# A change to a kernel

A Trainium2 kernel in raw Bass. Each change is traced through the code before it is run; then its result is given, and at the end why.

## The inputs

From the reference program:

~~~python
D_MODEL = 1024
BATCH = 1
SEQ = 512
DEPTH = 2
HEAD_DIM = 64
MLA_HEADS = 8
MLA_NOPE = 64
MLA_ROPE = 32
MLA_V = 64
MLA_Q_LORA = 384
MLA_KV_LORA = 256
ROPE_THETA = 10000.0
SWA_HEADS = 8
SWA_KV_HEADS = 2
SWA_WINDOW = 128
REL_BUCKETS = 32
REL_MAX_DIST = 128
FOX_HEADS = 16
D_FF = 4 * D_MODEL
D_PLE = 256
BLOCK_Q = 128
DN_ALPHA = (2 * DEPTH) ** 0.25
DN_BETA = (8 * DEPTH) ** -0.25
NORM_EPS = 1e-5
NEG_INF = -1e30
N_EVEN = (DEPTH + 1) // 2
N_ODD = DEPTH // 2
EVEN_SPLIT = (MLA_Q_LORA, MLA_KV_LORA, MLA_ROPE, SWA_HEADS * HEAD_DIM,
              SWA_KV_HEADS * HEAD_DIM, SWA_KV_HEADS * HEAD_DIM)
EVEN_IN = MLA_Q_LORA + MLA_KV_LORA + MLA_ROPE + (SWA_HEADS + 2 * SWA_KV_HEADS) * HEAD_DIM
EVEN_MIX = MLA_HEADS * MLA_V + SWA_HEADS * HEAD_DIM
ODD_SPLIT = (FOX_HEADS * HEAD_DIM, FOX_HEADS * HEAD_DIM, FOX_HEADS * HEAD_DIM, FOX_HEADS)
ODD_IN = 3 * FOX_HEADS * HEAD_DIM + FOX_HEADS
ODD_MIX = FOX_HEADS * HEAD_DIM
DEPTH_2 = 1
GLA_HEADS = 4
GLA_DK = 64
def setup_inputs(seed=0):
    out = dict(first_inputs(seed))
    for name, value in second_inputs(seed + 1).items():
        if name != "x":
            out[name + "_2"] = value
    return out
def setup_inputs(seed=0):
    import zlib
    import numpy as np
    out = dict(_drawn_inputs(seed))
    spreads = {}
    factors = {'ev_q_norm': 8.0,
     'ev_kv_norm': 8.0,
     'ev_sinks': 32.602,
     'ple_b_gate': 7.487,
     'b_gate_2': 8.0,
     'gla_norm_g_2': 7.882,
     'norm2_g_2': 4.797,
     'norm_f_g_2': 22.575,
     'rel_bias': 3.003}
    for name, (base, spread) in spreads.items():
        noise = np.random.default_rng([zlib.crc32(name.encode()), seed]).standard_normal(out[name].shape)
        drawn = base * np.exp(spread * noise) if base else spread * noise
        out[name] = __import__('jax').numpy.asarray(drawn.astype(out[name].dtype))
    for name, factor in factors.items():
        out[name] = (out[name] * factor).astype(out[name].dtype)
    return out
~~~

## The kernel

This version passes the check below. Parts that the changes do not touch are left out, as marked.

~~~python
from contextlib import ExitStack
import numpy as np
import concourse.bass as bass
from concourse import mybir
F32 = mybir.dt.float32
F32R = mybir.dt.float32r
ALU = mybir.AluOpType
ACT = mybir.ActivationFunctionType
P = 128
S = 512
T = S // P
D = 1024
KD = D // P
# ... lines 14 to 21 left out
HD = 64
MLA_H, SWA_H, FOX_H = 8, 8, 16
# ... lines 24 to 26 left out
BUCKETS, MAX_DIST, WINDOW = 32, 128, 128
D_FF, D_FF2 = 4096, 2816
HT_TILES = D_FF // P
PLE_K = 2
# ... lines 31 to 36 stand in the diff
          ("fox", 24), ("out1", 8), ("up1", 32), ("down1", 32), ("ple1", 10),
          ("gla", 24), ("out2", 8), ("ffn", 44), ("down2", 22)]
FIRST, CHUNKS = {}, 0
for _name, _n in STAGES:
# ... lines 41 to 44 left out
CAUSAL_S = [(0, 0), (2, 0), (0, 128), (1, 0)]
WINDOW_S = [(0, 0), (0, 128), (1, 0), (1, 256)]
# ... lines 47 to 87 left out
        self.engine, self.sem, self.n, self.extra = engine, sem, 0, 0
# ... lines 89 to 111 left out
def program(nc, d, out):
    ctx = ExitStack()
    with ctx:
        def sb(name, shape, dt=F32, at=ctx):
            return at.enter_context(nc.sbuf_tensor(name, shape, dt))
        def sem(name):
            return ctx.enter_context(nc.semaphore(name))
        X = sb("X", [P, T, D])
        XTH = sb("XTH", [P, KD, S], F32R)
        XTL = sb("XTL", [P, KD, S], F32R)
# ... lines 122 to 124 left out
        IDENT = sb("IDENT", [P, P])
        MASKROW = sb("MASKROW", [P, S])
        CHUNKTRI = sb("CHUNKTRI", [P, P])
        IDENT_R = sb("IDENT_R", [P, P], F32R)
        TRI_R = sb("TRI_R", [P, P], F32R)
        CHUNKTRI_R = sb("CHUNKTRI_R", [P, P], F32R)
        IDLE = sb("IDLE", [P, P], F32R)
        ZERO = sb("ZERO", [P, P], F32R)
        SPARE = sb("SPARE", [P, 64])
        EPS = sb("EPS", [P, 2])
        GAINS = sb("GAINS", [P, 7, KD])
        BIASES = sb("BIASES", [P, 4, KD])
        ONE = sb("ONE", [P, 1])
        MV = sb("MV", [P, T, 2])
        STD = sb("STD", [P, T])
        RSTD = sb("RSTD", [P, T])
# ... lines 141 to 144 left out
        PS = ctx.enter_context(nc.psum_tensor("PS", [P, 8, S], F32))
        PSF = PS[:, :, :].rearrange("p b n -> p (b n)")
# ... lines 147 to 159 left out
        ROPET = sb("ROPET", [P, S], at=prepare)
        prepare.close()
        gates = ExitStack()
        STEPS = sb("STEPS", [P, 7 * P], at=gates)
# ... lines 164 to 170 stand in the diff
        LF = sb("LF", [P, T * RANK], at=gates)
        gates.close()
        attend = ExitStack()
        AQH = sb("AQH", [P, 2, S], F32R, at=attend)
# ... lines 175 to 181 left out
        first = ExitStack()
# ... lines 183 to 204 left out
        CC_ROWS = sb("CC_ROWS", [RANK, S], at=second)
        CTOK = sb("CTOK", [P, T, RANK], at=second)
# ... lines 207 to 215 left out
        YN = HT[:, 16:24, :].rearrange("p (t k) n -> p t (k n)", t=T)
# ... lines 217 to 225 left out
        third = ExitStack()
# ... lines 227 to 231 left out
        OT = sb("OT", [P, T, 512], at=third)
        CW = sb("CW", [P, T, 3], at=third)
        U = sb("U", [P, T, S + 2], at=third)
# ... lines 235 to 242 stand in the diff
        KK = sb("KK", [P, 2, S], at=third)
        QIH = sb("QIH", [P, 2, P], F32R, at=third)
        QIL = sb("QIL", [P, 2, P], F32R, at=third)
# ... lines 246 to 273 left out
        TWH = sb("TWH", [P, KD, P], F32R, at=narrow)
        TWL = sb("TWL", [P, KD, P], F32R, at=narrow)
# ... lines 276 to 279 left out
        def key_lo(h, n=1):
            return (XTH if h < T else XTL)[:, T + h % T:T + h % T + n, :]
# ... lines 282 to 344 left out
        gates_logit = sem("fgate_logits")
        gates_ln = sem("fgate_ln")
        gates_z = sem("fgate_z")
        gates_log = sem("fgate_log")
        gates_sum = sem("fgate_sums")
        gates_rows = sem("fgate_rows")
# ... lines 351 to 370 left out
        gla_small = sem("gla_small")
        gla_prep = sem("gla_prep")
# ... lines 373 to 404 left out
        def _(sp):
# ... lines 406 to 415 left out
            def load_row(h):
# ... lines 417 to 420 left out
                src = d["gate_rows"][h - FOX0:h - FOX0 + 1, :].to_broadcast([P, S])
                sp.dma_start(BC[:, h % 2, :], src).then_inc(bc_landed[h % 2], 16)
# ... lines 423 to 435 left out
        def _(pool):
# ... lines 437 to 449 left out
            def stage(hi, lo, src, done):
                own(pool.tensor_scalar(hi, src, 1.0, 1.0, ALU.mult, ALU.mult))
                pool.tensor_tensor(lo, src, hi.bitcast(F32), ALU.subtract).then_inc(done, 1)
# ... lines 453 to 471 left out
            for half, (here, done) in enumerate(((half_landed, half_lo), (landed[0], lo_split))):
# ... lines 473 to 476 left out
                pool.tensor_tensor(WL[:, 0, w], RW[:, 0, w], WH[:, 0, w].bitcast(F32),
                                   ALU.subtract).then_inc(done, 1)
# ... lines 479 to 549 left out
        def _(pe):
            def mm(o, a, b, start, stop):
                return pe.matmul(o, a, b, start=start, stop=stop)
# ... lines 553 to 559 left out
            def mm3(o, ah, al, bh, bl, start, stop):
                mm(o, ah, bh, start, False)
                mm(o, ah, bl, False, False)
                return mm(o, al, bh, False, stop)
# ... lines 564 to 594 left out
            def features(c, bank, r=0, freed=None, steps=None):
                columns, k_tiles = (0, P, 2 * P, 3 * P), KD
                for k in range(k_tiles):
                    cc, u = c + k // 2, UNIT * (k % 2)
                    if k % 2 == 0:
                        chunk(cc, r)
                    for m, col in enumerate(columns):
                        if freed is not None and k == 0:
                            pe.wait_ge(mix_out, freed + m + 1)
                        w = slice(u + col, u + col + P)
                        x = mm3(PS[:, bank + m, :], WH[:, cc % WS, w], WL[:, cc % WS, w],
                                XTH[:, k, :], XTL[:, k, :], k == 0, k == k_tiles - 1)
                    if k % 2:
                        x.then_inc(chunk_used, 1)
                        if steps:
                            for step, t in steps[k // 2]:
                                step(t)
# ... lines 612 to 672 left out
            def qk(h):
# ... lines 674 to 682 left out
                rows = slice(a, a + (96 if kind == "mla" else HD))
                for step, (i, _) in enumerate(block_order(kind)):
                    k0 = max(0, i - 1) * P if kind == "swa" else 0
                    n = (i + 1) * P - k0
                    bank, col = (WINDOW_S if kind == "swa" else CAUSAL_S)[i]
# ... lines 688 to 696 left out
                    elif step % 2:
                        for j, _ in CAUSAL_ORDER[step - 1:step + 1]:
                            bank, col = CAUSAL_S[j]
# ... lines 700 to 719 left out
            def pv(h):
                window = kind_of(h) == "swa"
                s, v, bank = h % 2, h // 2 % 2, 6 + h % 2
# ... lines 723 to 760 left out
            def turn_tile(b, t):
# ... lines 762 to 772 left out
                src = YN[:, t, :] if kind == "rms" else X[:, t, :]
# ... lines 774 to 811 left out
            def hidden(c, groups, g0):
                def one(g, r):
                    if g >= 2:
                        pe.wait_ge(relued, g0 + g - 1 + 2 * r)
                    features(c + 4 * g, 4 * (g % 2), 8 * r)
# ... lines 817 to 840 left out
            def embed_tile(c, layer, half, t):
# ... lines 842 to 848 left out
                for k in range(PLE_K):
                    w = slice(UNIT * k, UNIT * (k + 1))
                    x = mm3(PS[:, t, :], EH[:, k, ts], EL[:, k, ts],
# ... lines 852 to 856 left out
            def gate_half(c, b=None, freed=None):
                def one(k, t):
                    ts, w = slice(t * P, (t + 1) * P), slice(UNIT * (k % 2), UNIT * (k % 2 + 1))
                    cc = (c + k // 2) % WS
                    return mm3(PS[:, 4 + t, :], XTH[:, k, ts], XTL[:, k, ts], WH[:, cc, w], WL[:, cc, w],
# ... lines 862 to 898 left out
            def biases(n):
# ... lines 900 to 904 left out
                for e in range(2):
                    h = 2 * n + e
                    x = mm(PS[:, 6 + e, 0:3 * P], REL[:, h:h + 1].to_broadcast([BUCKETS + 1, P]),
# ... lines 908 to 912 left out
            def opening(k, a, b, first):
                u = UNIT * (k % 2)
                for t in range(T):
                    ts = slice(t * P, (t + 1) * P)
                    mm(PS[:, 4 + t, 0:Q_LORA], a[:, k, ts], b[:, k // 2, u:u + Q_LORA], first, False)
                w = slice(u + Q_LORA, u + UNIT)
                return mm(PS[:, 0, :], b[:, k // 2, w], a[:, k, :], first, False)
            for ks in ((0,), (1,), (2, 3)):
                for k in ks:
                    pe.wait_ge(xt_hi, (1, 2, 3, 3)[k])
                    pe.wait_ge(hi_split, (1, 2, 4, 4)[k])
                    opening(k, XTH, WH, k == 0)
                for k in ks:
# ... lines 926 to 929 left out
                    opening(k, XTH, WL, False)
                for k in ks:
                    pe.wait_ge(xt_ready, k + 1)
                    x = opening(k, XTL, WH, False)
                if k % 2:
                    x.then_inc(chunk_used, 1)
            for k in range(4, KD):
# ... lines 937 to 940 left out
                for t in range(T):
                    ts = slice(t * P, (t + 1) * P)
                    mm3(PS[:, 4 + t, 0:Q_LORA], XTH[:, k, ts], XTL[:, k, ts],
                        WH[:, cc % WS, u:u + Q_LORA], WL[:, cc % WS, u:u + Q_LORA], k == 0, k == KD - 1)
                w = slice(u + Q_LORA, u + UNIT)
                x = mm3(PS[:, 0, :], WH[:, cc % WS, w], WL[:, cc % WS, w], XTH[:, k, :], XTL[:, k, :],
# ... lines 947 to 950 left out
            for k in range(KD):
# ... lines 952 to 954 left out
                for t in range(T):
# ... lines 956 to 958 left out
                    mm3(PS[:, 1 + t, 0:384], XTH[:, k, ts], XTL[:, k, ts],
# ... lines 960 to 963 left out
                x = mm3(PS[:, 5, :], WH[:, cc % WS, w], WL[:, cc % WS, w], XTH[:, k, :], XTL[:, k, :],
# ... lines 965 to 969 left out
            def turn_latent(n):
                f = LATENTS[n]
                for t in range(T):
                    x = pe.transpose(PS[:, 2 + n, t * P:(t + 1) * P], CQ[:, t, f * P:(f + 1) * P], IDENT[:, :])
                x.then_inc(lat_turned, 1)
            for k in range(KD):
# ... lines 976 to 978 left out
                for m in (2, 0, 1, 3) if k == 0 else range(4):
# ... lines 980 to 984 left out
                    x = mm3(PS[:, (6 + m) % 8, :], WH[:, cc % WS, w], WL[:, cc % WS, w],
                            XTH[:, k, :], XTL[:, k, :], k == 0, k == KD - 1)
# ... lines 987 to 995 left out
            for k in range(2):
                for m in (2, 3, 0, 1):
# ... lines 998 to 1000 left out
                    x = mm3(PS[:, m, :], WH[:, FIRST["kn"] % WS, w], WL[:, FIRST["kn"] % WS, w],
# ... lines 1002 to 1006 left out
            def late_piece(n):
# ... lines 1008 to 1010 left out
                for m in range(4):
                    w = slice(u + P * m, u + P * (m + 1))
                    if n in (3, 4):
                        k, ts = n - 3, slice(P * m, P * (m + 1))
                        x = mm3(PS[:, m, :], CTH[:, 3 + k, ts], CTL[:, 3 + k, ts],
                                WH[:, cc % WS, u:u + UNIT], WL[:, cc % WS, u:u + UNIT], k == 0, k == 1)
                    else:
                        k = n if n < 3 else n - 5
                        x = mm3(PS[:, 4 + m, :], WH[:, cc % WS, w], WL[:, cc % WS, w],
# ... lines 1020 to 1045 left out
                hidden(FIRST[name_up], groups, g0)
                down(FIRST[name_down], k_tiles, groups, g0, k0)
            block_end(0, "out0", "up0", "down0", 8, 0, 32, 0)
            boundary(1, FIRST["ple0"], lambda t: embed_tile(FIRST["ple0"], 0, 0, t))
# ... lines 1050 to 1083 stand in the diff
            tokens(chunk0 + 16, 0)
            pe.wait_ge(evac, 10)
            def first_scores(h):
                pe.wait_ge(evac, E_FOX - 1)
                qk(h)
            tokens(chunk0 + 20, 4, steps=[[], [(first_scores, FOX0)], [(qk, FOX0 + 1)], []])
            attend(FOX0)
            block_end(3, "out1", "up1", "down1", 8, 8, 32, 32)
            boundary(4, FIRST["ple1"], lambda t: embed_tile(FIRST["ple1"], 1, 0, t))
            embedding(FIRST["ple1"], 1, 4)
            c = FIRST["gla"]
            boundary(5, c)
# ... lines 1096 to 1109 stand in the diff
            pe.wait_ge(gla_prep, 3)
            tokens(c + 8, 0)
            pe.wait_ge(evac, 14)
            pe.wait_ge(gla_prep, 4)
            for f in range(2):
                for t in range(T):
                    o = PS[:, 4 + f, t * P:(t + 1) * P]
                    mm(o, GLH[:, t, f * P:(f + 1) * P], CHUNKTRI_R[:, :], True, False)
                    x = mm(o, GLL[:, t, f * P:(f + 1) * P], CHUNKTRI_R[:, :], False, True)
            x.then_inc(gla_small, 1)
            def score(t):
# ... lines 1121 to 1125 left out
                for h in range(GLA_H):
                    rows, p = slice(DK * (h % 2), DK * (h % 2 + 1)), h // 2
                    mm3(PS[:, 4 + h % 2, P * p:P * (p + 1)], KIH[rows, p, :], KIL[rows, p, :],
                        QIH[rows, p, :], QIL[rows, p, :], True, True)
                if t == 0:
                    pe.wait_ge(gla_keys, 1)
                for p in range(2):
                    x = pe.transpose(PS[:, 5, P * (p + 2):P * (p + 3)], KK[:, p, t * P:(t + 1) * P], IDENT[:, :])
                x.then_inc(gla_scored, 1)
            def key_values(t):
# ... lines 1136 to 1138 left out
                for e in range(2):
                    rows = slice(GCH * e, GCH * (e + 1))
                    for p in range(2):
                        w = slice(2 * DV * p, 2 * DV * (p + 1))
                        x = mm3(PS[:, 6 + e, w], KTH[rows, P * p:P * (p + 1)], KTL[rows, P * p:P * (p + 1)],
                                VH[rows, t, w], VL[rows, t, w], True, True)
                x.then_inc(gla_kv, 1)
            def output(t):
                pe.wait_ge(gla_states, t + 1)
                pe.wait_ge(gla_parts, t + 1)
                for p in range(2):
                    w = slice(2 * DV * p, 2 * DV * (p + 1))
                    for e in range(2):
                        mm3(PS[:, 6, w], QEH[:, e, p, :], QEL[:, e, p, :],
                            STH[:, e, p, :], STL[:, e, p, :], e == 0, False)
                    for h in (2 * p, 2 * p + 1):
                        w = slice(DV * h, DV * (h + 1))
                        x = mm3(PS[:, 6, w], SMH[:, w], SML[:, w], VH[:, t, w], VL[:, t, w],
                                False, h % 2 == 1)
                x.then_inc(gla_out, 1)
            def turn_output(t):
# ... lines 1160 to 1164 left out
                for f in range(GLA_H):
                    x = pe.transpose(PS[:, turned_bank(t), f * P:(f + 1) * P], OT[:, t, f * P:(f + 1) * P], IDENT[:, :])
                x.then_inc(out_turned, 1)
            s, v, o, f = score, key_values, output, turn_output
            features(c + 12, 0, freed=0, steps=[[], [(s, 0)], [(v, 0)], [(o, 0), (s, 1)]])
            features(c + 16, 0, freed=4, steps=[[(v, 1)], [(o, 1), (s, 2)], [(f, 0), (v, 2)],
                                                [(o, 2), (s, 3)]])
            features(c + 20, 0, freed=8, steps=[[(f, 1), (v, 3)], [(o, 3)], [(f, 2)], []])
# ... lines 1173 to 1187 left out
            for k in (4, 5):
                pe.wait_ge(conv_lo, k - 3)
                wide(c + k, 0, XTH[:, k, :], XTL[:, k, :], False)
            pe.wait_ge(conv_lo, 4)
            wide_end(c + 6, *((XTH[:, k, :], XTL[:, k, :]) for k in (6, 7)))
# ... lines 1193 to 1196 left out
        def _(ve):
            own = Order(ve, ve_own)
            M, A, SUB, MAX, MIN = ALU.mult, ALU.add, ALU.subtract, ALU.max, ALU.min
            def spread(ap, n, at=1):
                shape = list(ap.shape)
                return ap.unsqueeze(at).to_broadcast(shape[:at] + [n] + shape[at:])
# ... lines 1203 to 1206 left out
            for k in range(2):
                ve.wait_ge(xt_hi, k + 1)
                ve.tensor_tensor(XTL[:, k, :], XS[:, k, :], XTH[:, k, :].bitcast(F32), SUB).then_inc(xt_ready, 1)
            for j in range(1, 4):
                w = slice(2 * j, 2 * j + 2)
                ve.wait_ge(xt_hi, j + 2)
                ve.tensor_tensor(XTL[:, w, :], XS[:, w, :], XTH[:, w, :].bitcast(F32), SUB).then_inc(xt_ready, 2)
            ve.wait_ge(const_landed, CONST_ALL)
            ve.tensor_copy(IDENT_R[:, :], IDENT[:, :])
            ve.tensor_copy(TRI_R[:, :], TRI)
            ve.tensor_copy(CHUNKTRI_R[:, :], CHUNKTRI[:, :])
            ve.tensor_scalar(NSINK[:, :], SINK[:, :], -1.0, None, M).then_inc(consts_made, 1)
            ve.wait_ge(chunk_used, FIRST["ckv"])
            ve.tensor_copy(CQ[:, 0, 0:Q_LORA], PS[:, 4, 0:Q_LORA]).then_inc(bank_out, 1)
# ... lines 1221 to 1239 left out
            ve.tensor_tensor(ROT[HD:96, 2, :], ROT[HD:96, 0, :], ROT[HD:96, 1, :], A).then_inc(k_rotated, 1)
# ... lines 1241 to 1247 left out
            ve.tensor_tensor(CMV[:, :, 1], CMV[:, :, 0], CMV[:, :, 1], A).then_inc(lat_sq, 1)
# ... lines 1249 to 1254 left out
            for n, f in enumerate(LATENTS):
# ... lines 1256 to 1260 left out
                ve.scalar_tensor_tensor(CTL[:, f, :], PS[:, 2 + n, :], GAIN[:, f:f + 1],
                                        CTH[:, f, :].bitcast(F32), M, SUB).then_inc(lat_lo, 1)
            ve.wait_ge(k_turned_hi, 1)
            ve.tensor_tensor(key_lo(0)[HD:96, 0, :], ROT[HD:96, 2, :], KMH[HD:96, 0, :].bitcast(F32),
                             SUB).then_inc(k_turned_lo, 1)
            for e in range(2):
                ve.wait_ge(plain_out, 1 + e)
                for m in range(0, T, 2):
                    h = 2 * m + e
                    ve.tensor_tensor(key_lo(h, 3)[0:HD, 0::2, :], PS[HD * e:HD * (e + 1), m:m + 2, :],
                                     KMH[0:HD, h:h + 3:2, :].bitcast(F32), SUB).then_inc(keys_lo, 1)
# ... lines 1272 to 1274 left out
            def rope(h, n, done):
# ... lines 1276 to 1278 left out
                ve.scalar_tensor_tensor(QM[HD:96, hs, :], PS[HD:96, b, :], -MLA_SCALE, spread(rope_k, n),
                                        M, M).then_inc(done, 1)
                own.settled()
            def rope_sum(h, n):
                q = QM[HD:96, h:h + n, :]
                return ve.tensor_tensor(q, q, turned_part(h, n), A)
# ... lines 1285 to 1291 left out
            ve.tensor_tensor(AQL[0:96, 0, :], QM[0:96, 0, :], AQH[0:96, 0, :].bitcast(F32),
                             SUB).then_inc(first_staged, 1)
            rope_sum(2, 2).then_inc(queries_summed, 1)
            ve.wait_ge(queries_summed, 1)
            def sums(h):
                kind, s = kind_of(h), h % prob_slots(h)
                ve.wait_ge(expd, 4 * (h + 1))
                if kind == "swa":
                    ve.wait_ge(sunk, h - 7)
                    own(ve.tensor_tensor(SM[:, s, :], SM[:, s, :], ES[:, s, :], A))
                ve.reciprocal(SM[:, s, :], SM[:, s, :]).then_inc(summed, 1)
            def mask(h):
# ... lines 1304 to 1310 left out
                for i, in_bank in block_order(kind):
                    n = min(i + 1, 2) * P if kind == "swa" else (i + 1) * P
                    at = (WINDOW_AT if kind == "swa" else CAUSAL_AT)[i]
                    bank, col = (WINDOW_S if kind == "swa" else CAUSAL_S)[i]
# ... lines 1315 to 1323 left out
                    x = ve.tensor_tensor_reduce(out=probs(h)[:, at:at + n], in0=PS[:, bank, col:col + n],
                                                in1=other, scale=1.0, scalar=init, op0=A, op1=MIN,
                                                accum_out=MN[:, s, i:i + 1])
                    x.then_inc(masked, 1)
            def exp_bias(h):
                if h >= FOX0:
# ... lines 1330 to 1333 left out
                    own(ve.tensor_tensor(nb, mn, cq, SUB))
                    ve.tensor_tensor(nb, nb, cq, A).then_inc(biased, 1)
            def probs_lo(h):
                n = 896 if kind_of(h) == "swa" else 1280
                ve.wait_ge(pt_hi, h + 1)
                ve.tensor_tensor(PTL[:, h % 2, 0:n], PSF[:, turned_col(h):turned_col(h) + n],
                                 PTH[:, h % 2, 0:n].bitcast(F32), SUB).then_inc(pt_lo, 1)
            def out_lo(h):
                rows, tile = slice(HD * (h % 2), HD * (h % 2 + 1)), out_tile(h)
                ve.wait_ge(o_hi, h + 1)
                ve.tensor_tensor(XTL[rows, tile, :], PS[rows, 6 + h % 2, :],
                                 XTH[rows, tile, :].bitcast(F32), SUB).then_inc(o_lo, 1)
# ... lines 1346 to 1380 left out
            def affine(n, t):
# ... lines 1382 to 1386 left out
                ve.tensor_tensor(X[:, t, :], X[:, t, :], G[:, 1, :], A).then_inc(y_ready, 1)
            def boundary(b, end, embedding_layer=None):
                add, kind, n = BOUND[b]
                layer = kind == "layer"
                def residual(t):
                    if add:
# ... lines 1393 to 1397 left out
                        if layer:
                            sums = PSF[:, D * t:D * (t + 1)]
                            own(ve.scalar_tensor_tensor(sums, X[:, t, :], a, sums, M, A,
# ... lines 1401 to 1403 left out
                        else:
                            ve.scalar_tensor_tensor(X[:, t, :], X[:, t, :], a, PSF[:, D * t:D * (t + 1)],
                                                    M, A).then_inc(var_ready, 1)
# ... lines 1407 to 1410 left out
                def normed_tile(t):
                    x, scale_t, done = X[:, t, :], RSTD[:, t:t + 1], last_centred if t == T - 1 else centred
                    if layer:
                        ve.tensor_scalar(x, PSF[:, D * t:D * (t + 1)], MV[:, t, 0:1], scale_t,
                                         A, M).then_inc(done, 1)
                    elif b < 7:
                        ve.wait_ge(var_ready, 4 * n + t + 1)
                        ve.tensor_scalar(YN[:, t, :], x, scale_t, None, M).then_inc(done, 1)
# ... lines 1419 to 1424 left out
                if embedding_layer is not None:
                    ve.wait_ge(emb_hi, embedding_layer + 1)
                    ve.tensor_tensor(EL[:, :, :], ER[:, :, :], EH[:, :, :].bitcast(F32), SUB).then_inc(emb_ready, 1)
                def split(k, ts=slice(0, S)):
                    y = YT[:, k, ts]
                    if k == 0 and layer:
                        own(ve.tensor_scalar(y, y, GAINS[:, n, 0:1], BIASES[:, n, 0:1], M, A))
                    elif k == 0 and kind:
                        own(ve.tensor_scalar(y, y, GAINS[:, n, 0:1], None, M))
                    if k < SPLIT_K or not kind:
                        own(ve.tensor_copy(XTH[:, k, ts], y))
                    ve.tensor_tensor(XTL[:, k, ts], y, XTH[:, k, ts].bitcast(F32), SUB).then_inc(xt_ready, 1)
# ... lines 1437 to 1494 left out
            def gated_hidden(c, r0):
                def one(g, bank, r):
                    ve.wait_ge(gated, g + 1 + 2 * r)
                    h = HT[:, bass.ds(2 * g + 4 * r, 2), :]
                    ve.tensor_tensor(h, PS[:, bank + 2:bank + 4, :], GT[:, :, :], M).then_inc(relued, 1)
# ... lines 1500 to 1509 left out
            def split_tile(k, r=0):
                h = HT[:, k + 2 * r, :]
                own(ve.tensor_copy(HSH[:, k % 2, :], h))
                ve.tensor_tensor(HSL[:, k % 2, :], h, HSH[:, k % 2, :].bitcast(F32), SUB).then_inc(hs_ready, 1)
# ... lines 1514 to 1521 left out
            def add_embedding(t, w, n, layer, half):
                ve.wait_ge(emb_x, n + t + 1)
                if not half:
                    return ve.tensor_tensor(X[:, t, w], X[:, t, w], SG[:, t, :], A)
                ve.tensor_tensor(X[:, t, w], X[:, t, w], PS[:, t, :], A).then_inc(var_ready if layer else y_ready, 1)
# ... lines 1527 to 1531 left out
            def embedding(c, layer, b):
                for half in range(2):
                    w = slice(UNIT * half, UNIT * (half + 1))
                    n = 8 * layer + 4 * half
                    for t in range(T):
# ... lines 1537 to 1540 left out
                        ve.tensor_tensor(SG[:, t, :], PS[:, 4 + t, :], BG[:, w], A).then_inc(emb_z, 1)
# ... lines 1542 to 1562 left out
            boundary(0, FIRST["up0"])
            hidden(FIRST["up0"], 0)
            split_hidden(FIRST["down0"], 32)
# ... lines 1566 to 1583 stand in the diff
                                 spread(BF[:, :], T), A))
            ve.scalar_tensor_tensor(LA[:, :], LZ[:, :], -1.0, LZ[:, :], M, MAX).then_inc(gates_z, 1)
            ve.wait_ge(gates_ln, 1)
            ve.scalar_tensor_tensor(LF[:, :], LZ[:, :], 0.0, LA[:, :], MIN, SUB).then_inc(gates_log, 1)
            ve.wait_ge(chunk_used, c + 8)
# ... lines 1589 to 1594 stand in the diff
            ve.wait_ge(chunk_used, c + 16)
            ve.tensor_copy(KF[:, 4:8, :], PS[:, 4:8, :]).then_inc(evac, 1)
            ve.wait_ge(chunk_used, c + 20)
            ve.tensor_copy(VF[:, :, 0:UNIT], PS[:, 0:4, :]).then_inc(evac, 1)
# ... lines 1599 to 1608 left out
            pad_parts(TWH, TWL, TWR, gla_prep)
            ve.memset(QEH[:, :, :, :].bitcast(F32), 0.0)
            ve.memset(QEL[:, :, :, :].bitcast(F32), 0.0)
            ve.memset(ST[:, :, :], 0.0)
            ve.memset(U[:, :, 0:2], 0.0)
            own(ve.memset(PAT[:, :], 1.0))
            ve.wait_ge(chunk_used, c + 4)
# ... lines 1616 to 1622 stand in the diff
            own(ve.tensor_copy(gl, PSF[:, 0:T * 2 * P]))
            x = ve.scalar_tensor_tensor(ga, gl, -1.0, gl, M, MAX)
            x.then_inc(gla_prep, 1)
            ve.wait_ge(chunk_used, c + 8)
            own(ve.tensor_copy(VH[:, :, :], PS[:, 4:8, :]))
            ve.tensor_tensor(VL[:, :, :], PS[:, 4:8, :], VH[:, :, :].bitcast(F32), SUB).then_inc(evac, 1)
            ve.wait_ge(gla_act, 1)
            own(ve.scalar_tensor_tensor(gl, gl, 0.0, ga, MIN, SUB))
            own(ve.tensor_scalar(gl, gl, 1.0 / GATE_NORM, None, M))
            own(ve.tensor_copy(GLH[:, :, :], GL[:, :, :]))
            ve.tensor_tensor(GLL[:, :, :], GL[:, :, :], GLH[:, :, :].bitcast(F32), SUB).then_inc(gla_prep, 1)
            ve.wait_ge(gla_small, 3)
# ... lines 1635 to 1637 left out
            ve.tensor_tensor(by_chunk(KK[:, :, :]), ends.to_broadcast([P, 2, NCH, GCH]),
                             by_chunk(BT[:, :, :]), SUB).then_inc(gla_prep, 1)
            for n, (o, src) in enumerate(((QI, QG), (KI, KG))):
                ve.wait_ge(gla_act, n + 2)
                x = ve.tensor_tensor(o[:, :, :], o[:, :, :], src, M)
            own(x)
            def operands(t):
# ... lines 1645 to 1647 left out
                ve.tensor_tensor(KIL[:, :, :], KI[:, :, w], KIH[:, :, :].bitcast(F32), SUB)
                ve.tensor_tensor(QIL[:, :, :], QI[:, :, w], QIH[:, :, :].bitcast(F32), SUB).then_inc(gla_ops, 1)
            def cut_scores(t):
# ... lines 1651 to 1658 left out
                ve.tensor_tensor(KTL[:, :], PS[:, 5, 2 * P:4 * P], KTH[:, :].bitcast(F32), SUB)
                own.settled()
                ve.tensor_tensor(SML[:, :], SMF[:, :], SMH[:, :].bitcast(F32), SUB).then_inc(gla_cut, 1)
                if t < T - 1:
                    ve.wait_ge(gla_parts, t + 1)
            def states(t):
                ve.wait_ge(gla_kv, t + 1)
                for e in range(2):
                    own(ve.tensor_copy(STH[:, e, :, :], ST[:, :, :]))
                    x = ve.tensor_tensor(STL[:, e, :, :], ST[:, :, :], STH[:, e, :, :].bitcast(F32), SUB)
# ... lines 1669 to 1673 left out
                    for p in range(2):
                        for j in range(2):
                            rows, w = slice(DK * j, DK * (j + 1)), slice(DV * j, DV * (j + 1))
                            x = ve.scalar_tensor_tensor(
                                ST[rows, p, w], ST[rows, p, w], DEC[rows, p, 2 * t + e:2 * t + e + 1],
                                PS[rows, 6 + e, 2 * DV * p + DV * j:2 * DV * p + DV * (j + 1)], M, A)
                    own(x)
            def output_squares(t):
# ... lines 1682 to 1689 left out
                ve.tensor_tensor(OMV[:, :, 1], OMV[:, :, 0], OMV[:, :, 1], A).then_inc(out_sq, 1)
# ... lines 1691 to 1698 left out
            def output_lo(t):
                ve.wait_ge(gla_hi, t + 1)
                w = slice(t * P, (t + 1) * P)
                ve.tensor_tensor(OL[:, :, w], PS[:, turned_bank(t), :].rearrange("p (f n) -> p f n", f=4),
                                 OH[:, :, w].bitcast(F32), SUB).then_inc(out_cut, 1)
# ... lines 1704 to 1724 left out
            def conv_low(f):
                ve.wait_ge(conv_hi, f + 1)
                ve.tensor_tensor(XTL[:, 4 + f, :], CV[:, f, :], XTH[:, 4 + f, :].bitcast(F32), SUB).then_inc(conv_lo, 1)
            for f in range(T):
                ve.wait_ge(conv_scaled, f + 1)
                for j in (1, 2):
                    own(ve.scalar_tensor_tensor(CV[:, f, :], U[:, f, j:j + S], CW[:, f, j:j + 1],
                                                CV[:, f, :], M, A))
# ... lines 1733 to 1742 left out
        def _(act):
            own = Order(act, act_own)
            F = ACT
            def load(o, i, done):
                act.dma_start(o, i).then_inc(done, 16)
# ... lines 1748 to 1752 left out
            for k, here in enumerate((xs_half, xs_landed[0])):
                act.wait_ge(here, 16)
                act.copy(XTH[:, k, :], XS[:, k, :]).then_inc(xt_hi, 1)
            for j in range(1, 4):
                w = slice(2 * j, 2 * j + 2)
                act.wait_ge(xs_landed[j], 16)
                act.copy(XTH[:, w, :], XS[:, w, :]).then_inc(xt_hi, 1)
# ... lines 1760 to 1765 left out
            load(IDENT[:, :], d["ident"], const_landed)
# ... lines 1767 to 1793 left out
            spread_key(XTH[HD:96, T + 1:, :], key_lo(0)[HD:96, 0, :], T - 1)
            spread_key(XTL[HD:96, T:, :], key_lo(0)[HD:96, 0, :], T).then_inc(plain_out, 1)
# ... lines 1796 to 1802 left out
            def exps(h):
# ... lines 1804 to 1808 left out
                for done, (i, _) in enumerate(block_order(kind)):
                    if kind != "fox":
                        act.wait_ge(masked, 4 * h + done + 1)
# ... lines 1812 to 1823 left out
            def probs_hi(h):
# ... lines 1825 to 1828 left out
                act.copy(PTH[:, h % 2, 0:n], PSF[:, turned_col(h):turned_col(h) + n]).then_inc(pt_hi, 1)
            def out_hi(h):
                rows, tile = slice(HD * (h % 2), HD * (h % 2 + 1)), out_tile(h)
                act.wait_ge(o_ready, h + 1)
                act.copy(XTH[rows, tile, :], PS[rows, 6 + h % 2, :]).then_inc(o_hi, 1)
# ... lines 1834 to 1861 left out
            def boundary(b):
# ... lines 1863 to 1873 left out
                def copy_out(t, ks=slice(0, KD)):
                    act.wait_ge(x_turned, 4 * b + t + 1)
                    o = turned_at(b, t)
                    src = PSF[:, o:o + D].rearrange("p (k n) -> p k n", k=KD)
                    act.copy(YT[:, ks, t * P:(t + 1) * P], src[:, ks, :]).then_inc(yt_copied, 1)
                def features_ready(k, ts=slice(0, S)):
# ... lines 1880 to 1885 left out
                    if k >= SPLIT_K:
                        own(x)
                        x = act.copy(XTH[:, k, ts], y)
# ... lines 1889 to 1939 left out
            load(BF[:, :], d["b_forget"].to_broadcast([P, RANK]), fox_landed)
            load(STEPS[:, :], d["steps"], fox_landed)
            act.wait_ge(gates_z, 3)
            own(act.activation(LA[:, :], LA[:, :], F.Exp, scale=-1.0))
            act.activation(LA[:, :], LA[:, :], F.Ln, bias=1.0).then_inc(gates_ln, 1)
            act.wait_ge(gates_rows, 1)
            act.dma_start(d["gate_rows"], CC_ROWS[:, :]).then_inc(rows_stored, 16)
# ... lines 1947 to 1958 left out
            load(WG[:, :], d["w_gate_up"], gla_const)
            load(CW[:, :, :], d["conv_w"], gla_const)
            load(GN[:, :], d["gla_gain"].to_broadcast([P, DV]), gla_const)
            act.wait_ge(gla_prep, 3)
# ... lines 1963 to 1967 left out
            act.wait_ge(gla_prep, 5)
# ... lines 1969 to 2019 left out
            for f in range(T):
                act.wait_ge(conv_done, f + 1)
                act.copy(XTH[:, 4 + f, :], CV[:, f, :]).then_inc(conv_hi, 1)
            boundary(6)
            vectors(7)
            def gate(g, bank, r):
# ... lines 2026 to 2028 left out
                act.activation(GT[:, :, :], PS[:, bank:bank + 2, :], F.Silu).then_inc(gated, 1)
# ... lines 2030 to 2034 left out
def units(w):
    r, n = w.shape
# ... lines 2037 to 2041 left out
def stream_of(i):
    w = i["ev_w_in"][0]
    c_q, c_kv, k_r, q_s, k_s, v_s = np.split(w, np.cumsum([Q_LORA, KV_LORA, ROPE, 512, P]), axis=1)
    swap = lambda v: np.concatenate([v[..., ROPE // 2:], v[..., :ROPE // 2]], -1)
    pairs = lambda v, ax: np.take(v, [j for p in range(4) for j in (p, p + 4)], axis=ax)
    q_s = pairs(q_s.reshape(D, SWA_H, HD), 1).reshape(D, 512)
    pad = np.zeros((D, 64), w.dtype)
    parts = [by_group(np.concatenate([c_q, k_s], 1)),
             by_group(np.concatenate([c_kv, v_s, k_r, swap(k_r), pad], 1)), by_group(q_s)]
    uq = i["ev_w_uq"][0].reshape(Q_LORA, MLA_H, HD + ROPE)
    uq = np.concatenate([uq, swap(uq[..., HD:])], -1).reshape(Q_LORA, MLA_H * P)
# ... lines 2053 to 2056 left out
    wo = np.concatenate([wo[:512], pairs(wo[512:].reshape(SWA_H, HD, D), 0).reshape(512, D)], 0)
# ... lines 2058 to 2068 left out
    parts += [by_group(np.concatenate([w[:, :1536], w[:, 2064:], w[:, 1552:2064]], 1)), by_row(i["w_out_2"][0])]
    gate, up = (i[n][0].reshape(D, D_FF2 // 256, 256) for n in ("w_ffn_gate_2", "w_ffn_up_2"))
    parts += [by_group(np.concatenate([gate, up], 2).reshape(D, 2 * D_FF2)), by_row(i["w_ffn_down_2"][0])]
    s = np.concatenate(parts, 0)
    return np.ascontiguousarray(s.reshape(CHUNKS, 2, P, UNIT).transpose(0, 2, 1, 3).reshape(CHUNKS, P, CHUNK))
def shape_constants():
    f = np.float32
    p, j = np.arange(P)[:, None], np.arange(P)[None, :]
    maskrow = np.zeros((P, S), f)
    maskrow[:, S - P:] = np.where(j > p, f(BIG), f(0))
    chunktri = ((p <= j) & (p // GCH == j // GCH)).astype(f)
    steps = (np.arange(7 * P)[None, :] - 3 * P >= p).astype(f)
    inv = (1.0 / (10000.0 ** (np.arange(0, ROPE, 2, dtype=f) / ROPE))).astype(f)
    ang = inv[:, None] * np.arange(S, dtype=f)[None, :]
    rope = np.zeros((P, S), f)
    rope[64:96] = np.tile(np.cos(ang), (2, 1))
    rope[96:128] = np.concatenate([-np.sin(ang), np.sin(ang)])
# ... lines 2086 to 2091 left out
    onehot = np.zeros((BUCKETS + 1, 3 * P), f)
    onehot[bucket[inside], np.nonzero(inside)[0]] = 1
    onehot[BUCKETS, ~inside] = 1
    return {"ident": np.eye(P, dtype=f), "maskrow": maskrow, "chunktri": chunktri, "steps": steps,
            "rope": rope, "onehot": onehot}
def kernel(**inputs):
# ... lines 2098 to 2101 left out
    tiled = lambda w: np.ascontiguousarray(w.reshape(-1, P, w.shape[-1]).transpose(1, 0, 2))
    arrays = dict(shape_constants())
    arrays["stream"] = stream_of(i)
    arrays["x"] = tiled(i["x"][0])
    arrays["xt"] = tiled(i["x"][0].T)
    arrays["pt"] = np.stack([tiled(i["p"][layer, 0].T) for layer in range(DEPTH)])
    arrays["rel"] = np.concatenate([i["rel_bias"], np.full((1, SWA_H), -BIG, f)])
    arrays["sinks"] = i["ev_sinks"]
    arrays["gains"] = np.ascontiguousarray(
        np.concatenate([i["ev_q_norm"][0], i["ev_kv_norm"][0]]).reshape(5, P).T)
    arrays["gain_rows"] = np.stack([i["ln1_g"][0], i["ln2_g"][0], i["ln1_g"][1], i["ln2_g"][1],
                                    i["norm1_g_2"][0], i["norm2_g_2"][0], i["norm_f_g_2"]])
    arrays["bias_vecs"] = np.stack([i["ln1_b"][0], i["ln2_b"][0], i["ln1_b"][1], i["ln2_b"][1]])
    by_feature = lambda v: np.ascontiguousarray(v.reshape(-1, KD, P).transpose(2, 0, 1))
    arrays["gain_cols"] = by_feature(arrays["gain_rows"])
    arrays["bias_cols"] = by_feature(arrays["bias_vecs"])
    arrays["gate_bias"] = i["ple_b_gate"]
# ... lines 2119 to 2125 stand in the diff
    d = {n: nc.dram_tensor(n, a.shape, F32, kind="ExternalInput").ap() for n, a in arrays.items()}
    rows = nc.dram_tensor("bias_rows", (P, SWA_H, 3 * P), F32, kind="Internal").ap()
    d["bias_rows"] = rows
    pitch = SWA_H * 3 * P
    d["bias_skew"] = bass.AP(tensor=rows.tensor, offset=P - 1,
                             ap=[[pitch - 1, P], [3 * P, SWA_H], [1, 2 * P]])
    d["gate_rows"] = nc.dram_tensor("gate_rows", (RANK, S), F32, kind="Internal").ap()
    out = nc.dram_tensor("out", (P, T, D), F32, kind="ExternalOutput").ap()
    program(nc, d, out)
    r = run_bass_kernel_spmd(nc, [arrays], core_ids=[0])
    return np.ascontiguousarray(r.results[0]["out"].transpose(1, 0, 2)).reshape(1, S, D)
~~~

## The check

Each version is built for the chip and then run in the instruction-level simulator with its race detector on. The run must end, and the outputs must be finite and agree with the reference within bounds. A version can fail by a data race, a semaphore race, a deadlock, NaN or inf, wrong values, a read of memory that it has not written, or a refusal by the build. The simulator fills memory that was never written with NaN and refuses most reads of bytes that still belong to an earlier tile.

## Change 1, to the kernel above

~~~diff
--- before.py
+++ after.py
@@ -31,6 +31,7 @@
 GLA_H, DK, DV, GCH = 4, 64, 128, 64
 NCH = S // GCH
 RANK = 16
+LO_AT = 32
 GATE_NORM = 16.0
 STAGES = [("cq", 4), ("ckv", 4), ("qs", 4), ("kn", 1), ("uq", 3), ("vm", 1), ("out0", 8),
           ("up0", 32), ("down0", 32), ("ple0", 10),
@@ -164,7 +165,7 @@
         SWR = sb("SWR", [P, KD, RANK], at=gates)
         SWH = sb("SWH", [P, KD, P], F32R, at=gates)
         SWL = sb("SWL", [P, KD, P], F32R, at=gates)
-        ZT = sb("ZT", [RANK, S], at=gates)
+        ZT = sb("ZT", [LO_AT + RANK, S], at=gates)
         BF = sb("BF", [P, RANK], at=gates)
         LZ = sb("LZ", [P, T * RANK], at=gates)
         LA = sb("LA", [P, T * RANK], at=gates)
@@ -235,8 +236,8 @@
         _pad = sb("PAD_U", [P, 40], at=third)
         CV = sb("CV", [P, T, S], at=third)
         TWR = sb("TWR", [P, KD, RANK], at=third)
-        PAT = sb("PAT", [32, S], at=third)
-        WG = sb("WG", [RANK + 1, 2 * P], at=third)
+        PAT = sb("PAT", [LO_AT + RANK, S], at=third)
+        WG = sb("WG", [LO_AT + RANK, 2 * P], at=third)
         BT = sb("BT", [P, 2, S], at=third)
         QI = sb("QI", [P, 2, S], at=third)
         KI = sb("KI", [P, 2, S], at=third)
@@ -1050,34 +1051,39 @@
             embedding(FIRST["ple0"], 0, 1)
             chunk0 = FIRST["fox"]
             boundary(2, chunk0)
+            def narrow_products(bank, both, high):
+                for k in range(KD):
+                    mm(PS[:, bank, :], both[:, k, :], XTH[:, k, :], k == 0, False)
+                    x = mm(PS[:, bank, :], high[:, k, :], XTL[:, k, :], False, k == KD - 1)
+                return x
             def forget_logits(_):
                 pe.wait_ge(evac, 7)
                 pe.wait_ge(gates_z, 1)
-                for k in range(KD):
-                    x = mm3(PS[:, 0, :], SWH[:, k, :], SWL[:, k, :], XTH[:, k, :], XTL[:, k, :],
-                            k == 0, k == KD - 1)
-                x.then_inc(gates_logit, 1)
+                narrow_products(0, SWH, SWL).then_inc(gates_logit, 1)
             def turn_logits(_):
                 pe.wait_ge(gates_z, 2)
                 for t in range(T):
-                    x = pe.transpose(PS[:, 1, RANK * t:RANK * (t + 1)], ZT[:, t * P:(t + 1) * P],
-                                     IDENT[0:RANK, 0:RANK])
+                    for first, a in ((True, 0), (False, LO_AT)):
+                        rows = slice(a, a + RANK)
+                        x = mm(PS[:, 1, RANK * t:RANK * (t + 1)], ZT[rows, t * P:(t + 1) * P],
+                               IDENT[rows, rows], first, not first)
                 x.then_inc(gates_logit, 1)
             def forget_sums(_):
                 pe.wait_ge(evac, 8)
                 pe.wait_ge(gates_log, 1)
                 for t in range(T):
-                    mm(PS[0:RANK, 4, t * P:], LF[:, RANK * t:RANK * (t + 1)],
-                       STEPS[:, 3 * P:3 * P + S - t * P], t == 0, t == T - 1)
-                for u in range(T):
-                    for t in range(u + 1):
-                        x = mm(PS[:, 5, RANK * u:RANK * (u + 1)],
-                               STEPS[:, 3 * P + (u - t) * P:3 * P + (u - t + 1) * P],
-                               LF[:, RANK * t:RANK * (t + 1)], t == 0, t == u)
+                    x = mm(PS[0:RANK, 4, t * P:], LF[:, RANK * t:RANK * (t + 1)],
+                           STEPS[:, 3 * P:3 * P + S - t * P], t == 0, t == T - 1)
+                x.then_inc(gates_sum, 1)
+            def turn_sums(_):
+                pe.wait_ge(gates_rows, 1)
+                for t in range(T):
+                    x = pe.transpose(PS[:, 5, RANK * t:RANK * (t + 1)], CC_ROWS[:, t * P:(t + 1) * P],
+                                     IDENT[0:RANK, 0:RANK])
                 x.then_inc(gates_sum, 1)
             features(chunk0 + 4, 4, steps=[[], [(forget_logits, 0)], [(turn_logits, 0)], []])
             pe.wait_ge(gates_z, 3)
-            features(chunk0 + 8, 0, steps=[[], [(forget_sums, 0)], [], []])
+            features(chunk0 + 8, 0, steps=[[], [(forget_sums, 0)], [(turn_sums, 0)], []])
             pe.wait_ge(gates_rows, 2)
             features(chunk0 + 12, 4)
             pe.wait_ge(evac, 9)
@@ -1096,14 +1102,11 @@
             def low_rank(_):
                 pe.wait_ge(evac, 13)
                 pe.wait_ge(gla_prep, 1)
-                for k in range(KD):
-                    x = mm3(PS[:, 2, :], TWH[:, k, :], TWL[:, k, :], XTH[:, k, :], XTL[:, k, :],
-                            k == 0, k == KD - 1)
-                x.then_inc(gla_small, 1)
+                narrow_products(2, TWH, TWL).then_inc(gla_small, 1)
             def gates(_):
                 pe.wait_ge(gla_prep, 2)
                 for t in range(T):
-                    x = mm(PSF[:, 2 * P * t:2 * P * (t + 1)], PAT[0:RANK + 1, t * P:(t + 1) * P],
+                    x = mm(PSF[:, 2 * P * t:2 * P * (t + 1)], PAT[:, t * P:(t + 1) * P],
                            WG[:, :], True, True)
                 x.then_inc(gla_small, 1)
             tokens(c + 4, 4, steps=[[], [(low_rank, 0)], [(gates, 0)], []])
@@ -1566,18 +1569,20 @@
             boundary(1, FIRST["ple0"], 0)
             embedding(FIRST["ple0"], 0, 1)
             boundary(2, 0)
-            def pad_parts(hi, lo, src, done):
-                for v in (hi, lo):
-                    ve.memset(v[:, :, RANK:].bitcast(F32), 0.0)
-                own(ve.tensor_copy(hi[:, :, 0:RANK], src[:, :, :]))
-                ve.tensor_tensor(lo[:, :, 0:RANK], src[:, :, :], hi[:, :, 0:RANK].bitcast(F32), SUB).then_inc(done, 1)
+            def pad_parts(both, high, src, done):
+                ve.memset(high[:, :, RANK:].bitcast(F32), 0.0)
+                own(ve.memset(both[:, :, RANK:].bitcast(F32), 0.0))
+                ve.tensor_copy(both[:, :, 0:RANK], src[:, :, :])
+                own(ve.tensor_copy(high[:, :, 0:RANK], src[:, :, :]))
+                ve.tensor_tensor(both[:, :, LO_AT:LO_AT + RANK], src[:, :, :], high[:, :, 0:RANK].bitcast(F32),
+                                 SUB).then_inc(done, 1)
             ve.wait_ge(fox_landed, 48)
             pad_parts(SWH, SWL, SWR, gates_z)
             c = FIRST["fox"]
             ve.wait_ge(chunk_used, c + 4)
             ve.tensor_scalar(QF[:, 0:4, :], PS[:, 0:4, :], -HD ** -0.5, None, M).then_inc(evac, 1)
             ve.wait_ge(gates_logit, 1)
-            ve.tensor_copy(ZT[:, :], PS[0:RANK, 0, :]).then_inc(gates_z, 1)
+            ve.tensor_copy(ZT[:, :], PS[0:LO_AT + RANK, 0, :]).then_inc(gates_z, 1)
             ve.wait_ge(gates_logit, 2)
             lz = LZ[:, :].rearrange("p (t h) -> p t h", t=T)
             own(ve.tensor_tensor(lz, PS[:, 1, 0:T * RANK].rearrange("p (t h) -> p t h", t=T),
@@ -1589,6 +1594,7 @@
             ve.tensor_scalar(QF[:, 4:8, :], PS[:, 4:8, :], -HD ** -0.5, None, M).then_inc(evac, 1)
             ve.wait_ge(gates_sum, 1)
             ve.tensor_copy(CC_ROWS[:, :], PS[0:RANK, 4, :]).then_inc(gates_rows, 1)
+            ve.wait_ge(gates_sum, 2)
             ve.tensor_copy(CTOK[:, :, :].rearrange("p t h -> p (t h)"), PS[:, 5, 0:T * RANK]).then_inc(gates_rows, 1)
             ve.wait_ge(chunk_used, c + 12)
             ve.tensor_copy(KF[:, 0:4, :], PS[:, 0:4, :]).then_inc(evac, 1)
@@ -1616,7 +1622,8 @@
             ve.tensor_scalar(QG[:, :, :], PS[:, 0:2, :], DK ** -0.5, None, M)
             ve.tensor_copy(KG[:, :, :], PS[:, 2:4, :]).then_inc(evac, 1)
             ve.wait_ge(gla_small, 1)
-            ve.tensor_copy(PAT[0:RANK, :], PS[0:RANK, 2, :]).then_inc(gla_prep, 1)
+            ve.tensor_copy(PAT[0:RANK, :], PS[0:RANK, 2, :])
+            ve.tensor_copy(PAT[LO_AT:, :], PS[LO_AT:LO_AT + RANK, 2, :]).then_inc(gla_prep, 1)
             ve.wait_ge(gla_small, 2)
             gl = GL[:, :, :].rearrange("p t n -> p (t n)")
             ga = GA[:, :, :].rearrange("p t n -> p (t n)")
@@ -2119,7 +2126,8 @@
     arrays["w_forget"] = tiled(i["od_w_in"][0][:, 3 * D:])
     arrays["b_forget"] = i["od_b_f"]
     arrays["w_gate"] = tiled(i["w_in_2"][0][:, 1536:1552])
-    arrays["w_gate_up"] = np.concatenate([i["w_gate_up_2"][0], i["b_gate_2"]])
+    w = i["w_gate_up_2"][0]
+    arrays["w_gate_up"] = np.concatenate([w, i["b_gate_2"], np.zeros((LO_AT - RANK - 1, w.shape[1]), f), w])
     arrays["conv_w"] = np.ascontiguousarray(i["conv_w_2"][0].reshape(3, T, P).transpose(2, 1, 0))
     arrays["gla_gain"] = i["gla_norm_g_2"]
     nc = bacc.Bacc("TRN2", target_bir_lowering=False, num_devices=1)
~~~

### Trace

1. The hunks in order.
- `LO_AT = 32` is added.
- `ZT` grows to [48, 512]; `PAT` to [48, 512]; `WG` to [48, 256].
- PE: `narrow_products` replaces `mm3` (two matmuls per k) into bank 0 and bank 2. `turn_logits` replaces one transpose per t by two accumulating matmuls into bank 1, operands on partitions 0:16 and 32:48. `forget_sums` loses the bank 5 matmuls. New `turn_sums` transposes `CC_ROWS` into bank 5, waits on `gates_rows`, increments `gates_sum`.
- PE `gates`: contraction over all 48 rows of `PAT` and `WG`.
- DVE `pad_parts`: `both` holds hi in columns 0:16 and lo in 32:48; `high` holds hi.
- DVE: `ZT` copy of 48 partitions; new wait `gates_sum >= 2`; a second `PAT` copy.
- Host: `w_gate_up` becomes 16 + 1 + 15 + 16 rows.

2. `pad_parts`: is every byte written, and in order? `both[:, :, 16:]` is zeroed under `own`, `both[:, :, 0:16]` is copied from `src`, and `both[:, :, 32:48]` is rewritten by the `tensor_tensor`. The body of `Order` is left out; `own` is used as a same-engine wait on the wrapped instruction. The rewrite of columns 32:48 follows `own(ve.memset(both...))`. Its read of `high[:, :, 0:RANK]` follows `own(ve.tensor_copy(high...))`. The two unwrapped instructions write ranges that no later DVE instruction here touches, and they precede the `then_inc(done, 1)` on a queue that the Trainium skill's "PSUM — Partial Sum Buffer" page calls strict FIFO. All 128 columns of both tensors have a writer before `pe.wait_ge(gates_z, 1)`.

3. `narrow_products`: values. Output partition m is column m of the stationary operand. Partitions 0:16 collect hi·XH + hi·XL, partitions 32:48 collect lo·XH (columns 32:48 of `high` are zero), the rest zero. `start` is set only at k = 0 on the first matmul, which covers all 128 partitions and 512 columns of the bank; `stop` at k = 7 on the second. The sum of rows 0:16 and 32:48 equals the three `mm3` terms. The 48-partition copy into `ZT` reads only partitions this group wrote.

4. `turn_logits` by hand. For t = 0: matmul A has `ZT[0:16, 0:128]` stationary, `IDENT[0:16, 0:16]` moving, output `PS[:, 1, 0:16]`, start set. Matmul B has `ZT[32:48, 0:128]` and `IDENT[32:48, 32:48]`, the same output `PS[:, 1, 0:16]`, start clear. t = 2 writes columns 32:48, t = 3 columns 48:64, each as the same A, B pair. Operands are legal: both fp32 in SBUF, both start at partition 32 in B, and `IDENT[32:48, 32:48]` is a 16×16 identity. Accumulation flags: A of t = 1 clears the bank's bits after group 0 has closed, and data stay, so the arithmetic is right if A and B run one after the other.

5. Do A and B run one after the other? The Trainium skill's "TensorE: Matmul & The Clock Gate" page says the row of the tile position comes from the operands' start partition, and that small-K matmuls in distinct row groups run concurrently, starting a few ns apart. A (K = 16, partition 0) is row tile 0; B (K = 16, partition 32) is row tile 32; both have the same tile size. The Trainium skill's "PSUM — Partial Sum Buffer" page states that different row tiles may not access one bank at the same time, that software must synchronise them, and that two such writes into one bank × quadrant raise the collision error at four or more fp32 columns. Here each write has 16 columns and spans all four quadrants of bank 1. Between A and B the code has only the loop `for first, a in ((True, 0), (False, LO_AT))`: no semaphore, no wait. The sole wait, `pe.wait_ge(gates_z, 2)`, stands before the t loop. The eight matmuls alternate row tiles 0, 32, 0, 32 into bank 1, giving seven unsynchronised neighbours. For comparison, the passing code splits its row tiles by bank: `score` sends `rows` by `h % 2` to bank `4 + h % 2`, and `key_values` sends `e` to bank `6 + e`. The new code does not, so this is a PSUM bank conflict at t = 0.

6. `gates_sum` and `gates_rows`. PE: `forget_sums` raises `gates_sum` to 1 on the t = 3 matmul. DVE waits for 1, copies `PS[0:RANK, 4, :]` into `CC_ROWS`, `gates_rows` = 1. PE `turn_sums` waits `gates_rows >= 1`, writes bank 5 columns 0:16 up to 48:64, `gates_sum` = 2. DVE waits for 2, copies to `CTOK`, `gates_rows` = 2, which PE awaits before `features(chunk0 + 12, 4)`. No cycle: DVE's earlier wait `chunk_used >= c + 8` is met before `features(chunk0 + 8, ...)` begins, and `turn_sums` sits at step index 2 after `forget_sums` at index 1. Each semaphore has one incrementing engine. Bank 5 was last read by the `QF[:, 4:8, :]` evacuation, covered by `pe.wait_ge(evac, 8)` earlier on the PE queue. ACT's DMA of `CC_ROWS` and the transposes are both reads.

7. Values of `turn_sums`. `CC_ROWS[h, s]` sums `LF` over tokens up to s; the removed matmuls formed the same sums with tokens on partitions. Transposing [16, 128] blocks yields [128, 16] per t, the layout `CTOK` expects. The removed block carried no wait of its own.

8. `PAT` and `WG`. `own(ve.memset(PAT[:, :], 1.0))` fills 48 rows; the copies rewrite rows 0:16 and 32:48, the second from PSUM partitions 32:48 to SBUF partitions 32:48. `WG` rows: w, bias at row 16, 15 zero rows, w again: 16 + 1 + 15 + 16 = 48, matching the tile. Rows 17:32 contribute 1 × 0. The result is (hi + lo)·w + bias. These matmuls all start at partition 0, one row tile. `f` in `kernel` is already used in `np.full((1, SWA_H), -BIG, f)`. `gla_prep` reaches 2 on the second copy, and `pe.wait_ge(gla_prep, 2)` holds the matmuls until then.

9. Space. Only partition counts grow (16 to 48, 32 to 48, 17 to 48); bytes per partition are unchanged.

10. Weighing. Semaphore counts, initialisation and arithmetic close in steps 2, 3, 6, 7 and 8. The one open fault is step 5: consecutive matmuls from row tiles 0 and 32 write the same columns of bank 1 with nothing ordering them, on every pass through `turn_logits`. Whether the build or the race detector reports it first rests on lines not printed; as a hazard it is a bank conflict. The forecast is a failure by data race at the first pair in `turn_logits`.

Verdict before the run: it fails with a data race (chance of passing: 27 in 100).

### Result

The version failed with a data race.

~~~text
PsumBankConflict: PSUM bank conflict (core 0): PE WRITE(PS) and the earlier PE WRITE(PS) both use PSUM bank 1, partitions 0-31, and nothing orders them: the earlier instruction is PE instruction #3367 and engine PE is only synchronized with PE instructions through #3342. PSUM collision: two Tensor Engine matmuls from different row tiles (stationary operands at SBUF partitions 0 and 32, tiling mode 32x128) write the same PSUM bank quadrant (partitions 0-127 and 0-127) without ordering. The PE array runs different row tiles of one tiling mode concurrently; on trn2 this is NRT error 1004 (PSUM_COLLISION) at 4 or more fp32 columns per matmul and silently wrong sums at 1-2 columns.
Prior Instruction I-4208 :  PE Matmult wait:S[fgate_z]>=2 out=[dt.float32@PS_set+512:[[4096, 128], [1, 16]]] in=[dt.float32@IDENT_set:[[128, 16], [1, 16]], dt.float32@ZT_set:[[512, 16], [1, 128]]] start_tensor_calc=True stop_tensor_calc=False tile_size=(32, 128) tile_position=(0, 0) 
Current Instruction I-4209 :  PE Matmult out=[dt.float32@PS_set+512:[[4096, 128], [1, 16]]] in=[dt.float32@IDENT_set+4128:[[128, 16], [1, 16]], dt.float32@ZT_set+16384:[[512, 16], [1, 128]]] start_tensor_calc=False stop_tensor_calc=True tile_size=(32, 128) tile_position=(32, 0) 
~~~

## Trying a fix

Step 5 found this: `turn_logits` pairs stationary operands at partitions 0 and 32, instructions I-4208 and I-4209, on bank 1. A repair can give both one row tile. Contracting all 48 rows of `ZT` against `IDENT` columns 0:16, then 32:48, keeps the sum and starts both at partition 0.

~~~diff
--- before.py
+++ after.py
@@ -1065,7 +1065,6 @@
                 for t in range(T):
                     for first, a in ((True, 0), (False, LO_AT)):
-                        rows = slice(a, a + RANK)
-                        x = mm(PS[:, 1, RANK * t:RANK * (t + 1)], ZT[rows, t * P:(t + 1) * P],
-                               IDENT[rows, rows], first, not first)
+                        x = mm(PS[:, 1, RANK * t:RANK * (t + 1)], ZT[:, t * P:(t + 1) * P],
+                               IDENT[0:LO_AT + RANK, a:a + RANK], first, not first)
                 x.then_inc(gates_logit, 1)
             def forget_sums(_):
~~~

Every matmul in `turn_logits` now starts at partition 0, so queue order suffices in bank 1. Each selects 16 of the 48 written rows; the others meet zeros, and rows 16:32 of `ZT` are finite zeros. No semaphore count or space total changes. The remaining risk is a later fault that the first one hid, in `turn_sums`, the 48-row `gates` or the second `PAT` copy; steps 6 to 8 found none there. Chance of passing: 88 in 100.

The patched version passed the check.

The run confirms that `turn_logits` passes with one row tile; the patched version was not run on a chip. The patch cures the fault: both matmuls of each t read all 48 rows of `ZT` from partition 0, so PE queue order governs bank 1. It gives up only the overlap of the two row tiles, which was the hazard; the rest of the change stays. One row tile was not the only possible repair: separate banks for the two row tiles, or a semaphore between their writes, would also have kept them apart. The instruction numbers I-4208 and I-4209 come from the message, not from step 5.

## Why change 1 failed

The rule that decides the case stands in the two pages cited in step 5: the operands' start partition picks the row tile, different row tiles run concurrently, and software must keep them from accessing one bank at the same time. Before the change each t had a single transpose, and all four started at partition 0, so one row tile did every write.

A chip would meet this fault too: the message gives error 1004 at four or more columns, and these writes have 16 (this kernel on a chip: not run).

The trace in hindsight. The forecast was right, and step 5 decided it. The doubt of step 10 is settled: the build accepted the kernel and the simulator's race detector stopped it. Step 2 rested on the left-out body of `Order`, and step 6 in part on left-out lines about bank 5. The patched version keeps `pad_parts`, `narrow_products`, `turn_sums` and the 48-row `PAT` and `WG` unchanged and passed, so the conclusions of steps 2, 3, 6, 7, 8 and 9 hold in the simulator.

To carry over. When a change adds matmuls with a contraction under 128 whose operands start at different 32-partition offsets, list the PSUM bank and quadrant each one writes. Two row tiles of one tiling mode on one bank and quadrant need a wait or an explicit drain between them, or can be avoided with separate banks or quadrants, or with operands that start at one partition; accumulation flags and PE program order do not separate them.
